# A change to a kernel

A Trainium2 kernel in raw Bass. Each change is traced through the code before it is run; then its result is given, and at the end why.

## The inputs

From the reference program:

~~~python
D_MODEL = 2048
BATCH = 1
SEQ = 256
DEPTH = 1
N_MIXERS = 3
HEAD_DIM = 64
N_HEADS = D_MODEL // HEAD_DIM
BRANCH = N_HEADS * HEAD_DIM
N_KV_A = N_HEADS // 8
KV_A = N_KV_A * HEAD_DIM
WINDOW = 128
BLOCK = 128
NORM_EPS = 1e-6
NEG = -1e30
A_COLS = BRANCH + 2 * KV_A + BRANCH
B_COLS = 4 * BRANCH
C_COLS = 4 * BRANCH + N_HEADS
HEAD_DIM_2 = 128
MOBA_HEADS = 8
MOBA_BLOCK = 256
MOBA_TOPK = 3
DSA_HEADS = 8
IDX_HEADS = 16
IDX_DIM = 64
DSA_TOPK_MAX = 256
D_FF = 4 * D_MODEL
ROPE_THETA = 10000.0
Q_CHUNK = 32
RMS_EPS = 1e-6
MOBA_W = MOBA_HEADS * HEAD_DIM_2
DSA_W = DSA_HEADS * HEAD_DIM_2
IN_SIZES = (3 * MOBA_W, 3 * DSA_W, IDX_HEADS * IDX_DIM, IDX_DIM, IDX_HEADS, D_MODEL, D_MODEL)
D_IN = 3 * MOBA_W + 3 * DSA_W + IDX_HEADS * IDX_DIM + IDX_DIM + IDX_HEADS + 2 * D_MODEL
_drawn_inputs = setup_inputs
def setup_inputs(seed=0):
    out = dict(first_inputs(seed))
    for name, value in second_inputs(seed + 1).items():
        if name != "x":
            out[name + "_2"] = value
    return out
def setup_inputs(seed=0):
    import zlib
    import numpy as np
    out = dict(_drawn_inputs(seed))
    spreads = {}
    factors = {'g_post': 2.715,
     'g_pre_mix_2': 2.948,
     'g_post_mix_2': 65.128,
     'g_pre_ffn_2': 69.134,
     'g_post_ffn_2': 120.921}
    for name, (base, spread) in spreads.items():
        noise = np.random.default_rng([zlib.crc32(name.encode()), seed]).standard_normal(out[name].shape)
        drawn = base * np.exp(spread * noise) if base else spread * noise
        out[name] = __import__('jax').numpy.asarray(drawn.astype(out[name].dtype))
    for name, factor in factors.items():
        out[name] = (out[name] * factor).astype(out[name].dtype)
    return out
~~~

## The kernel

This version passes the check below. Parts that the changes do not touch are left out, as marked.

~~~python
from contextlib import ExitStack
import numpy as np
import concourse.bass as bass
from concourse import mybir
F32 = mybir.dt.float32
F32R = mybir.dt.float32r
ALU = mybir.AluOpType
ACT = mybir.ActivationFunctionType
AX = mybir.AxisListType
P = 128
D = 2048
SEQ = 256
T = SEQ // P
KT = D // P
CH = 512
KG = 2
UNIT = KG * CH
SLOTS = 4
UPT = KT // KG
# ... lines 20 to 23 left out
HEADS_A = 32
DH_A = 64
KV_A = 4
GROUP_A = HEADS_A // KV_A
KV_COLS = KV_A * DH_A
WINDOW = 128
MASK_W = P + SEQ
# ... lines 31 to 42 left out
SCALE_A = DH_A ** -0.5
# ... lines 44 to 48 left out
PICKED = -3.0e38
# ... lines 50 to 54 left out
CHUNKS = D // CH
STEPS = (2, 3, 4, 5, 6, 7, 8, 9, 10, 11)
SLOT_SUMS, SLOT_GATE, SLOT_TURN = 10, 12, 14
STEPS_LAST = (2, 3, 4, 5, 6, 7, 8, 9, 10, 10)
SUMS_LAST, GATE_LAST, TURN_LAST = 10, 10, 12
ADA_FIRST, ADA_AHEAD = 64, 2
INDEX_AT = {2: (0, 1), 3: (2, 3), 4: (4, 5, 6, 7), 5: (8, 9), 6: (10, 11, 12, 13), 7: (14, 15)}
C_ID = 0
C_ONE = C_ID + P
C_DIST = C_ONE + P
# ... lines 65 to 94 left out
def two_block_kernel(nc, x_in, w_in_a, w_out_a, w_ada, w_in_2, w_moba, w_dsa, w_o, w_ff1, w_ff2,
                     b_ada, g_post, g_post_mix, g_post_ffn, sinks, vecs_in, consts_in, out):
    ctx = ExitStack()
    with ctx:
        def sb(name, shape, dt=F32, on=ctx):
            return on.enter_context(nc.sbuf_tensor(name, shape, dt))
# ... lines 101 to 117 left out
        pre_shift = sb("pre_shift", [P, KT])
# ... lines 119 to 130 left out
        with ExitStack() as a:
# ... lines 132 to 139 left out
            bias1 = sb("bias1", [P, 2, MASK_W], on=a)
# ... lines 141 to 143 left out
            slope_cur = sb("slope_cur", [P, GROUP_A], on=a)
# ... lines 145 to 192 left out
        dist8 = consts[:, C_DIST:C_DIST + MASK_W]
        causal = consts[:, C_CAUSAL:C_CAUSAL + MASK_W]
        ones = consts[:, C_ONE:C_ONE + P]
        banks = [ctx.enter_context(nc.psum_tensor(f"bank{n}", [P, CH], F32)) for n in range(8)]
        PAIR_A, PAIR_B = 0, 1
        pair = [banks[0:2], banks[2:4]]
        SCORES, TURNED, OUTS = 4, 6, 7
# ... lines 200 to 206 left out
        evicted = [[sem(f"evicted_{'ab'[p]}{t}") for t in range(T)] for p in range(2)]
# ... lines 208 to 223 left out
        mod_columns = sem("mod_columns")
        mod_ready = sem("mod_ready")
# ... lines 226 to 248 left out
        heads_cur = sem("heads_cur")
        sink_scaled = sem("sink_scaled")
        bias_ready = sem("bias_ready")
        s1_ready = sem("s1_ready")
        s1_seen = sem("s1_seen")
        s1_masked = sem("s1_masked")
# ... lines 255 to 304 left out
        SUMS_GATE = (0, 4)
        GATE_UNITS = (96, 192)
        ADA_OUT = (range(4, 8), range(1, 8), range(0, 5))
        ADA_WO = (range(1, 7), range(1, 7), range(0, 4))
# ... lines 309 to 318 stand in the diff
        LAST_BANKS = [(t, half * KG + c) for t in range(T) for half in range(2) for c in range(KG)]
        w_a = w_in_a.rearrange("(k p) n -> p k n", p=P)
        w_oa = w_out_a.rearrange("(k p) n -> p k n", p=P)
        w_2 = w_in_2.rearrange("(k p) n -> p k n", p=P)
# ... lines 323 to 340 left out
        def _(sp):
# ... lines 342 to 346 left out
            def load_chunk(turn, w, col):
                for s in range(UPT):
                    load(turn, s, w[:, KG * s:KG * s + KG, bass.ds(col, CH)])
            def load_pair(turn, col):
                for s in range(UPT):
                    w, k = (w_m, s) if s < UPT // 2 else (w_d, s - UPT // 2)
                    load(turn, s, w[:, KG * k:KG * k + KG, bass.ds(col, CH)])
# ... lines 354 to 357 left out
            for s in range(UPT):
# ... lines 359 to 362 left out
                load(TURN_KV, s, w_a[:, KG * s:KG * s + KG, D:D + CH], s < SLOTS)
# ... lines 364 to 371 left out
            for s in range(2 * UPT):
                k = KG * (s // 2)
                col, cols = (COL_QI + CH, CH) if s % 2 else (COL_KI, KI_COLS)
                load(TURN_KI, s, w_2[:, k:k + KG, col:col + cols])
# ... lines 376 to 401 left out
        def _(pool):
            def init_acc(acc, part, n):
                pool.memset(acc[:, :], 0.0).then_inc(acc_zero, 1)
                pool.wait_ge(acc_zero, n + 1)
                pool.dma_start(acc[0:1, :], b_ada[:, part * D:(part + 1) * D]).then_inc(acc_init[n], 16)
# ... lines 407 to 416 left out
                load_ada(m + n, n % 4, part, k + n // 2, n % 2, 4, isinstance(m, int) and m + n < 4)
            def load_group(i, n):
                if n < 4 or n >= 12:
# ... lines 420 to 438 stand in the diff
                    pool.wait_ge(sum_rows, n)
                pool.tensor_tensor(sum_lo[:, :], part, sum_hi[:, n % 2, :].bitcast(F32), ALU.subtract)\
                    .then_inc(sum_lo_ready, 1)
# ... lines 442 to 445 left out
            for n in range(UPT):
                load_first(0, n, SC1, 0)
            pool.wait_ge(consts_loaded, 16)
# ... lines 449 to 463 stand in the diff
            load_gain(1, g_post_mix)
            with pool.Fori(0, 4) as g:
                load_tiles(g * 8 + 64, GT1, g * 4)
# ... lines 467 to 470 left out
            pool.wait_ge(gain_ready, 4)
            init_acc(acc_a, SC2, 4)
            with pool.Fori(0, CHUNKS - 1) as c:
# ... lines 474 to 480 stand in the diff
            with pool.Fori(0, 8) as it:
                load_tiles(it * 4 + 160, GT2, it * 2, 2)
            for q in range(4):
                rest_of_sum(SUMS_GATE[1] + q, gate_quarter(q))
        @block.scalar
        def _(act):
            def split(turn, s, first=False):
# ... lines 488 to 491 left out
                act.activation(used(w_hi, turn, s), used(raw, turn, s), ACT.Copy).then_inc(hi_ready, 1)
# ... lines 493 to 502 left out
                act.activation(x_rstd[:, :], x_sq[:, :], ACT.Sqrt).then_inc(x_root, 1)
            def norm_row(r):
                act.wait_ge(rstd_spread, r)
# ... lines 506 to 512 stand in the diff
                    src = norm_tmp[:, s % 2, kk * SEQ:(kk + 1) * SEQ]
                    if r:
                        ins = act.activation(h_hi[:, k, :], src, ACT.Identity, bias=pre_shift[:, k:k + 1])
                    else:
                        ins = act.activation(h_hi[:, k, :], src, ACT.Copy)
                    ins.then_inc(n_rounded, 1)
# ... lines 519 to 528 left out
            def load_sqrt():
                act.activation(root_one[:, :], ones[:, 0:1], ACT.Sqrt)
            def round_sum(n, part, units):
                act.wait_ge(ada_done, units)
                if n >= 2:
                    act.wait_ge(sum_rows, n - 1)
                act.activation(sum_hi[:, n % 2, :], part, ACT.Copy).then_inc(sum_hi_ready, 1)
# ... lines 536 to 540 left out
            def residual_turn(r, turn, p, chunk, n, scratch, y):
                for s in range(TILE_FROM + 1):
# ... lines 543 to 552 left out
            def round_h(src, s):
                act.activation(h_hi[:, KG * s:KG * s + KG, :], src[:, KG * s:KG * s + KG, :], ACT.Copy)\
# ... lines 555 to 560 left out
            def square_y(p, t, turn, chunk, n, col, scratch):
                chunk_result(t, turn, chunk)
                act.wait_ge(y_squared, n)
                act.activation(scratch[:, :], pair[p][t][:, :], ACT.Square, accum_out=y_sq[:, t, col:col + 1])\
# ... lines 565 to 570 left out
            act.activation(ones_r[:, :], ones, ACT.Copy).then_inc(ones_ready, 1)
            act.wait_ge(vecs_loaded, 16)
            act.activation(cond[:, :], vecs[:, V_C:V_C + KT], ACT.Sigmoid).then_inc(cond_sig, 1)
# ... lines 574 to 578 left out
            for t in range(T):
                chunk_result(t, TURN_KV, 0)
                kv = pair[PAIR_A][t][:, :]
                act.activation(q1_tok[:, t, :].rearrange("p (h r d) -> p h r d", h=KV_A, r=2),
                               kv[:, 0:KV_COLS].rearrange("p (h d) -> p h d", h=KV_A).unsqueeze(2)
                               .to_broadcast([P, KV_A, 2, DH_A]), ACT.Copy, scale=x_rstd[:, t:t + 1]).then_inc(kv_tok, 1)
                act.activation(v1[:, t, :], kv[:, KV_COLS:2 * KV_COLS], ACT.Copy, scale=x_rstd[:, t:t + 1])\
                    .then_inc(evicted[PAIR_A][t], 1)
            def keep_q1(turn):
                for t in range(T):
                    chunk_result(t, turn, turn)
                    act.activation(q1_tok[:, t, :], pair[PAIR_B][t][:, :], ACT.Copy, scale=x_rstd[:, t:t + 1])\
                        .then_inc(evicted[PAIR_B][t], 1)
            def turn_q1(i):
                act.wait_ge(k1_ready, T)
                for t in range(T):
                    act.wait_ge(evicted[PAIR_A][t], 1)
                    act.wait_ge(q1_turned, i * T + t + 1)
                    act.activation(q1_t[:, :, t * P:t * P + P], two(banks[TURNED + t][:, :], 4), ACT.Copy)\
                        .then_inc(q1_t_ready, 1)
                act.activation(k1_cur[:, :], k1_t[:, bass.ds(i, 1), :], ACT.Copy).then_inc(kv_cur_ready, 1)
                act.activation(v1_cur[:, :, :], v1[:, :, bass.ds(i * DH_A, DH_A)], ACT.Copy).then_inc(kv_cur_ready, 1)
# ... lines 601 to 607 stand in the diff
                                   accum_out=l_cur[:, k, 0:1])
                    act.activation(s1[:, k % 2, P:MASK_W], s1[:, k % 2, P:MASK_W], ACT.Exp, bias=neg_cur[:, k, 1:2],
                                   scale=SCALE_A, accum_out=l_cur[:, k, 1:2]).then_inc(p1_ready, 1)
                if 1 <= k <= GROUP_A:
                    act.wait_ge(p1_turned, i * GROUP_A + k + 2)
                    act.activation(p1_t[:, (k - 1) % 2, :], banks[TURNED][:, 0:MASK_W], ACT.Copy)\
# ... lines 614 to 619 left out
            def z_sigmoid(c, turn):
                for t in range(T):
                    chunk_result(t, turn, turn)
                    act.wait_ge(og_turned, c * T + t + 1)
# ... lines 624 to 629 stand in the diff
                    if at == n:
                        attn1(i, k)
                if n == sums:
                    sink_share(i)
# ... lines 634 to 636 left out
            for s in range(UPT):
                split(TURN_Q, s + AHEAD)
                if s == 3:
                    for t in range(T):
                        act.wait_ge(k1_turned, t + 1)
                        act.activation(k1_t[:, :, t * P:t * P + P], two(banks[TURNED + t][:, :], KV_A), ACT.Copy)\
                            .then_inc(k1_ready, 1)
            keep_q1(TURN_Q)
            with act.Fori(0, CHUNKS - 1) as i:
                for s in range(UPT):
                    split(i * 2 + TURN_ZQ, s + AHEAD)
                    attn1_slot(i, s, STEPS, SLOT_SUMS, SLOT_GATE)
                for s in range(UPT):
                    split(i * 2 + TURN_ZQ + 1, s + AHEAD)
                    attn1_slot(i, UPT + s, STEPS, SLOT_SUMS, SLOT_GATE)
                keep_q1(i * 2 + TURN_ZQ + 1)
            last = CHUNKS - 1
            for s in range(UPT):
                split(TURN_Z_LAST, s + AHEAD)
                attn1_slot(last, s, STEPS_LAST, SUMS_LAST, GATE_LAST)
# ... lines 657 to 661 left out
            for s in range(UPT):
                split(TURN_OUT, s + AHEAD)
                attn1_slot(last, UPT + s, STEPS_LAST, SUMS_LAST, GATE_LAST)
# ... lines 665 to 677 left out
            def keep_turned(count, dst, heads=4):
                for t in range(T):
                    act.wait_ge(i_turned, count + t + 1)
                    act.activation(dst[:, :, t * P:t * P + P], two(banks[TURNED + t][:, 0:heads * P], heads), ACT.Copy)\
                        .then_inc(i_t_ready, 1)
            def index_relu(h):
# ... lines 684 to 686 left out
                act.activation(s2[:, h % 2, :], index_bank(h)[:, 0:MASK_W], ACT.Relu).then_inc(i_relu, 1)
            ki_t = v2[:, 0:1, 0:SEQ]
            norm_turn(1, TURN_QI)
            for s in range(2 * UPT):
# ... lines 691 to 693 left out
                if s == 2 * UPT - 2:
                    act.wait_ge(mm_done, unit_of(TURN_KI, s) + 1)
                    act.activation(v2[0:KI_COLS, 1, 0:SEQ], pair[PAIR_B][0][0:KI_COLS, 0:SEQ], ACT.Copy)\
                        .then_inc(ki_copied, 1)
                    for t in range(T):
                        act.sem_inc(evicted[PAIR_B][t], 1)
            def keep_qk(n, dst):
                for t in range(T):
                    act.wait_ge(qk_turned, n * T + t + 1)
                    act.activation(dst[:, :, t * P:t * P + P], two(banks[TURNED + t][:, :], 4), ACT.Copy)\
                        .then_inc(qk_ready, 1)
            def attn2(g, k):
                if 1 <= k <= 4:
                    act.wait_ge(p2_turned, g * 4 + k)
                    act.activation(p2_t[:, :], banks[TURNED][:, 0:MASK_W], ACT.Copy).then_inc(p2_t_ready, 1)
                if k < 4:
                    act.wait_ge(neg2_ready, g * 4 + k + 1)
                    act.activation(s2[:, k % 2, 0:P], s2[:, k % 2, 0:P], ACT.Exp, bias=m2[:, k % 2, 0:1], scale=SCALE_2,
                                   accum_out=l2[:, k % 2, 0:1])
                    act.activation(s2[:, k % 2, P:MASK_W], s2[:, k % 2, P:MASK_W], ACT.Exp, bias=m2[:, k % 2, 1:2],
                                   scale=SCALE_2, accum_out=l2[:, k % 2, 1:2]).then_inc(p2_ready, 1)
# ... lines 715 to 718 left out
            def group_rest(g):
# ... lines 720 to 727 left out
                for t in range(T):
                    chunk_result(t, g * 3 + TURN_GRP + 2, g * 3 + TURN_GRP + 2)
                    act.activation(v2[:, t, :], pair[PAIR_B][t][:, :], ACT.Copy).then_inc(evicted[PAIR_B][t], 1)
# ... lines 731 to 747 left out
            def keep_gate(n, c, turn, chunk):
                dst = (gate_a, gate_b)[n]
                for t in range(T):
                    chunk_result(t, turn, chunk)
                    act.wait_ge(y_tok_ready, c * T + t + 1)
                    act.activation(dst[:, t, :], pair[n][t][:, :], ACT.Sigmoid).then_inc(evicted[n][t], 1)
# ... lines 754 to 796 left out
            def relu(p, c, turn):
                for t in range(T):
                    chunk_result(t, turn, c + CHUNK_FF1)
                    act.wait_ge(f_turned, c * T + t + 1)
                    act.activation(f_tok[:, t, :], pair[p][t][:, :], ACT.Relu).then_inc(evicted[p][t], 1)
# ... lines 802 to 819 left out
            for s in range(UPT):
                split(TURN_FF2 - 1, s + AHEAD)
                if s == 3:
                    for t in range(T):
                        act.wait_ge(f_t_ready[t], 1)
                    act.wait_ge(mm_done, (TURN_FF2 - 1) * UPT + 4 // KG)
# ... lines 826 to 830 left out
            relu(PAIR_B, 15, TURN_FF1 + 15)
# ... lines 832 to 852 left out
            for n, (t, c) in enumerate(LAST_BANKS):
                act.wait_ge(y_last, n // KG + 1)
# ... lines 855 to 860 left out
        def _(dve):
# ... lines 862 to 866 left out
            def add_ada(m, slot, acc, k, half, loads):
# ... lines 868 to 870 left out
                part = acc[:, half * (D // 2):(half + 1) * (D // 2)]
                dve.scalar_tensor_tensor(part, ada_slot(slot), cond[:, bass.ds(k, 1)], part, ALU.mult, ALU.add)\
                    .then_inc(ada_done, 1)
            def ada(m, n, acc, k):
                add_ada(m + n, n % 2, acc, k, n % 2, (m + n - n % 2 - ADA_FIRST // 2) * 8 + 16)
            def ada_first(m, n, acc, k):
                add_ada(m + n, n % 4, acc, k, n % 2, (m + n - n % 4) * 4 + 16)
            def y_stats(r, t, squares):
# ... lines 879 to 882 left out
                dve.tensor_scalar(y_var[:, t:t + 1], y_var[:, t:t + 1], 1.0 / D, EPS, ALU.mult, ALU.add)\
                    .then_inc(y_stat, 1)
            def add_residual(r, t, y):
# ... lines 886 to 889 left out
                for c in range(CHUNKS):
                    piece = x[:, t, c * CH:(c + 1) * CH]
                    dve.scalar_tensor_tensor(piece, y[:, t, c * CH:(c + 1) * CH], y_rstd[:, t:t + 1], piece,
                                             ALU.mult, ALU.add).then_inc(x_new, 1)
            def residual_turn(r, turn, p, uses, y):
                for s in range(TILE_FROM + 1):
                    split(turn, s + AHEAD)
                for t in range(T):
                    y_stats(r, t, (r * CHUNKS - 1) * T + t + 2)
                    scale_y(p, t, (r * CHUNKS - 1) * T + t + 2, CHUNKS - 1, y)
                    for q in (PAIR_A, PAIR_B):
                        dve.wait_ge(evicted[q][t], uses[q])
# ... lines 902 to 909 stand in the diff
            def norm_stats(r):
                dve.wait_ge(x_squared, T * CHUNKS * (r + 1))
                dve.tensor_reduce(x_sq[:, :], x_sq_part[:, :, :], AX.X, ALU.add).then_inc(x_stat, 1)
                dve.wait_ge(x_stat, X_STATS[r] + 1)
                dve.tensor_scalar(x_sq[:, :], x_sq[:, :], 1.0 / D, EPS, ALU.mult, ALU.add).then_inc(x_stat, 1)
                dve.wait_ge(x_root, r + 1)
                dve.reciprocal(x_rstd[:, :], x_rstd[:, :]).then_inc(x_stat, 1)
                if r == 0:
                    return
                dve.wait_ge(x_stat, X_STATS[r] + 3)
                for t in range(T):
                    ins = dve.tensor_scalar(rstd_diag[:, t, :], ident, x_rstd[:, t:t + 1], None, ALU.mult)
                ins.then_inc(x_stat, 1)
            def norm_scale(r, s, gain):
# ... lines 924 to 928 left out
                for kk in range(KG):
                    k = KG * s + kk
                    cols = slice(kk * SEQ, (kk + 1) * SEQ)
                    src = banks[SCORES + s % 4][:, cols]
                    if r:
                        ins = dve.scalar_tensor_tensor(norm_tmp[:, s % 2, cols], src, gain[:, k:k + 1], rstd_row[:, :],
                                                       ALU.mult, ALU.mult)
                    else:
                        ins = dve.tensor_scalar(norm_tmp[:, s % 2, cols], src, gain[:, k:k + 1], None, ALU.mult)
                    ins.then_inc(n_scaled, 1)
            def norm_lo(r, s):
                for kk in range(KG):
                    k = KG * s + kk
                    dve.wait_ge(n_rounded, KT * r + k + 1)
                    src = norm_tmp[:, s % 2, kk * SEQ:(kk + 1) * SEQ]
                    hi = h_hi[:, k, :].bitcast(F32)
                    if r:
                        ins = dve.scalar_tensor_tensor(h_lo[:, k, :], src, pre_shift[:, k:k + 1], hi, ALU.add,
                                                       ALU.subtract)
                    else:
                        ins = dve.tensor_tensor(h_lo[:, k, :], src, hi, ALU.subtract)
                ins.then_inc(h_lo_ready, 1)
# ... lines 951 to 953 left out
                norm_scale(r, 1, gain)
                norm_lo(r, 1)
                norm_scale(r, 2, gain)
# ... lines 957 to 962 stand in the diff
                        norm_lo(r, s + 2)
            def low_h(src, s, done):
                dve.wait_ge(h_hi_ready, done + s + 1)
# ... lines 966 to 976 stand in the diff
                part = post_gain[:, q * CH:(q + 1) * CH]
                dve.tensor_tensor(part, banks[bank][:, :], part, ALU.mult).then_inc(gain_ready, 1)
            def chunk_result(t, turn, chunk):
# ... lines 980 to 983 left out
            def scale_y(p, t, n, col, y):
                dve.wait_ge(y_squared, n)
                dve.tensor_tensor(y[:, t, col * CH:(col + 1) * CH], pair[p][t][:, :],
                                  post_gain[:, col * CH:(col + 1) * CH], ALU.mult).then_inc(evicted[p][t], 1)
            dve.sem_inc(s1_masked, 2)
# ... lines 989 to 992 left out
            dve.tensor_tensor(cond[:, :], cond[:, :], vecs[:, V_C:V_C + KT], ALU.mult).then_inc(cond_ready, 1)
            dve.wait_ge(ident_loaded, 16)
            for s in range(AHEAD):
                norm_scale(0, s, vecs[:, V_PRE:V_PRE + KT])
# ... lines 997 to 999 left out
            norm_turn(0, TURN_KV, vecs[:, V_PRE:V_PRE + KT])
            norm_stats(0)
# ... lines 1002 to 1006 left out
            dve.tensor_scalar(sink_sc[:, :], sink[:, :], 1.0 / SCALE_A, None, ALU.mult).then_inc(sink_scaled, 1)
            dve.wait_ge(consts_loaded, 16)
            dve.wait_ge(sink_scaled, 1)
            def set_heads(i):
                dve.tensor_copy(slope_cur[:, :], consts[:, bass.ds(i * GROUP_A + C_SLOPE, GROUP_A)])
                dve.tensor_copy(sink_raw_cur[:, :], sink[:, bass.ds(i * GROUP_A, GROUP_A)])
                dve.tensor_copy(sink_cur[:, :], sink_sc[:, bass.ds(i * GROUP_A, GROUP_A)]).then_inc(heads_cur, 1)
            def attn1_scores(i, j):
                h = i * GROUP_A + j
                dve.wait_ge(bias_ready, h + 1)
                dve.wait_ge(s1_ready, h + 1)
                dve.wait_ge(p1_turned, h + 1)
                if j == 0:
                    dve.wait_ge(heads_cur, i + 1)
                dve.sem_inc(s1_seen, 1)
                for t, (c0, c1) in enumerate(((0, P), (P, MASK_W))):
                    ins = dve.tensor_tensor_reduce(s1[:, j % 2, c0:c1], banks[SCORES + j % 2][:, c0:c1],
                                                   bias1[:, j % 2, c0:c1], 1.0, LOWEST, ALU.add, ALU.max,
                                                   m1[:, j % 2, t:t + 1])
                ins.then_inc(s1_masked, 1)
                dve.wait_ge(s1_masked, h + 3)
                dve.tensor_scalar(neg_cur[:, j, :], m1[:, j % 2, :], sink_cur[:, j:j + 1], -SCALE_A, ALU.max, ALU.mult)\
                    .then_inc(neg1_ready, 1)
            def sums1(i):
                dve.wait_ge(p1_ready, i * GROUP_A + GROUP_A)
                dve.tensor_tensor(sink_e[:, :, :], neg_cur[:, :, :],
                                  sink_raw_cur[:, :].unsqueeze(2).to_broadcast([P, GROUP_A, T]), ALU.add)\
                    .then_inc(l1_step, 1)
            def gate_z(i):
                for t in range(T):
                    dve.wait_ge(z_sig, i * T + t + 1)
                    dve.scalar_tensor_tensor(z_silu[:, t, :], pair[PAIR_A][t][:, :], x_rstd[:, t:t + 1], z_silu[:, t, :],
                                             ALU.mult, ALU.mult).then_inc(evicted[PAIR_A][t], 1)
            def gate_o(i):
# ... lines 1041 to 1046 left out
                for t in range(T):
                    dve.wait_ge(evicted[PAIR_A][t], i + 2)
                    part = z_silu[:, t, :].rearrange("p (j d) -> p j d", d=DH_A)
                    inv = l_cur[:, :, t:t + 1].to_broadcast([P, GROUP_A, DH_A])
                    dve.tensor_tensor(part, part, inv, ALU.mult).then_inc(o_gated, 1)
            def gate_turned(i):
                dve.wait_ge(o1_kept, i * 2 + 3)
                for t in range(T):
                    tokens = slice(t * P, (t + 1) * P)
                    dve.wait_ge(og_turned, i * T + T + t + 1)
                    dve.tensor_tensor(o_gated_t[:, bass.ds(i * 4, 4), tokens], two(banks[TURNED + t][:, :], 4),
                                      o_t[:, :, tokens], ALU.mult).then_inc(og_ready, 1)
            def attn1_slot(i, n, steps, sums, gate, turn):
# ... lines 1060 to 1109 left out
            def rope(src, dst, stepped, use, t, n, heads, half, cos0, sin0, copies=1):
# ... lines 1111 to 1122 left out
                for r in range(2):
                    ins = dve.tensor_tensor(rb[:, :, r, :], xin[:, :, 1 - r, :], wide(sin), ALU.mult)
                ins.then_inc(stepped, 1)
                dve.wait_ge(stepped, use + 1)
                rows = dst.rearrange("p (h r d) -> p h r d", h=heads * copies, r=2)
                for c in range(copies):
                    for r in range(2):
                        ins = dve.tensor_tensor(rows[:, c * heads:(c + 1) * heads, r, :], ra[:, :, r, :], rb[:, :, r, :],
                                                (ALU.subtract, ALU.add)[r])
                ins.then_inc(rot_ready, 1)
            def index_add(h):
# ... lines 1134 to 1136 left out
                for t, (c0, c1) in enumerate(((0, P), (P, MASK_W))):
                    base = (score if h else causal)[:, c0:c1]
                    ins = dve.scalar_tensor_tensor(score[:, c0:c1], s2[:, h % 2, c0:c1], w_idx[:, t, h:h + 1], base,
                                                   ALU.mult, ALU.add)
                ins.then_inc(i_added, 1)
            def top_round(r):
                if r:
                    dve.wait_ge(top_step, 2 * r)
                for t, (c0, c1) in enumerate(((0, P), (P, MASK_W))):
                    ins = dve.max(top8[:, t, :], score[:, c0:c1])
                ins.then_inc(top_step, 1)
                dve.wait_ge(top_step, 2 * r + 1)
                for t, (c0, c1) in enumerate(((0, P), (P, MASK_W))):
                    ins = dve.match_replace(score[:, c0:c1], top8[:, t, :], score[:, c0:c1], PICKED)
                ins.then_inc(top_step, 1)
# ... lines 1152 to 1185 left out
            def attn2_scores(g, k):
                h = g * 4 + k
                if k < 4:
# ... lines 1189 to 1192 left out
                    for t, (c0, c1) in enumerate(((0, P), (P, MASK_W))):
                        ins = dve.tensor_tensor_reduce(s2[:, k % 2, c0:c1], banks[SCORES + k % 2][:, c0:c1],
                                                       mask_cur[:, c0:c1], 1.0, LOWEST, ALU.add, ALU.max,
                                                       m2[:, k % 2, t:t + 1])
                    ins.then_inc(s2_masked, 1)
                    dve.wait_ge(s2_masked, h + 1)
                    dve.tensor_scalar(m2[:, k % 2, :], m2[:, k % 2, :], -SCALE_2, None, ALU.mult).then_inc(neg2_ready, 1)
# ... lines 1200 to 1245 left out
            dve.tensor_scalar(score[:, :], score[:, :], PICKED_BELOW, MASKED, ALU.is_gt, ALU.mult).then_inc(mask_ready, 1)
# ... lines 1247 to 1260 left out
            def gate_ya(c):
                for t in range(T):
                    dve.wait_ge(y_turned, c * T + t + 1)
                    dve.wait_ge(evicted[PAIR_A][t], c * 2 + 14)
# ... lines 1265 to 1267 left out
                    dve.tensor_tensor(y_tok[:, t, :], pair[PAIR_A][t][:, :], gate_a[:, t, :], ALU.mult)\
                        .then_inc(evicted[PAIR_A][t], 1)
            def gate_y(c):
                for t in range(T):
                    chunk_result(t, c * 3 + TURN_YAB, c * 4 + CHUNK_YAB + 1)
                    dve.wait_ge(evicted[PAIR_B][t], c * 2 + 16)
                    dve.tensor_tensor(gate_b[:, t, :], pair[PAIR_B][t][:, :], gate_b[:, t, :], ALU.mult)\
                        .then_inc(evicted[PAIR_B][t], 1)
                for t in range(T):
                    dve.wait_ge(evicted[PAIR_A][t], c * 2 + 15)
                    dve.wait_ge(evicted[PAIR_B][t], c * 2 + 17)
# ... lines 1279 to 1314 left out
            def square(p, use):
                for t in range(T):
                    dve.wait_ge(evicted[p][t], use + 1)
                    dve.tensor_tensor(f_tok[:, t, :], f_tok[:, t, :], f_tok[:, t, :], ALU.mult).then_inc(f_sq, 1)
# ... lines 1319 to 1350 left out
            square(PAIR_B, 32)
# ... lines 1352 to 1372 left out
            for n, (t, c) in enumerate(LAST_BANKS):
# ... lines 1374 to 1376 left out
                dve.tensor_tensor(y2[:, t, c * CH:(c + 1) * CH], banks[t * CHUNKS + c][:, :],
                                  post_gain[:, c * CH:(c + 1) * CH], ALU.mult).then_inc(y_scaled, 1)
# ... lines 1379 to 1382 left out
        def _(pe):
# ... lines 1384 to 1387 left out
            def unit_tile(s, t, hi, lo, k0, p, first, last, cols=CH):
                for kk in range(KG):
                    w = slice(kk * CH, kk * CH + cols)
                    mm = three(pair[p][t][:, 0:cols], hi[:, k0 + kk, t * P:(t + 1) * P],
                               lo[:, k0 + kk, t * P:(t + 1) * P], w_hi[:, s % SLOTS, w], w_lo[:, s % SLOTS, w],
                               first and kk == 0, last and kk == KG - 1)
                return mm
            def unit(turn, s, hi, lo, k0, p, use, first, last, cols=CH):
                pe.wait_ge(lo_ready, unit_of(turn, s) + 1)
                for t in range(T):
                    if first and not (isinstance(use, int) and use == 0):
                        pe.wait_ge(evicted[p][t], use)
                    mm = unit_tile(s, t, hi, lo, k0, p, first, last, cols)
                    if last and t == 0:
                        mm.then_inc(front_done, 1)
                mm.then_inc(mm_done, 1)
            def chunk_unit(turn, s, p, use, h=None, cols=CH):
# ... lines 1405 to 1425 stand in the diff
                            pe.wait_ge(lo_ready, unit_of(turn, s) + 1)
                        mm = unit_tile(s, t, h_hi, h_lo, KG * s, p, False, s == UPT - 1)
                        if t == 0 and s == UPT - 1:
                            mm.then_inc(front_done, 1)
                        elif t:
                            mm.then_inc(mm_done, 1)
            def turn_rows(src, t, n, dst, ready):
                for b in range(n):
                    ins = pe.transpose(dst[:, b * P:(b + 1) * P], src[:, t, b * P:(b + 1) * P], ident)
                ins.then_inc(ready, 1)
            def norm_turned(r, s):
                if r:
                    pe.wait_ge(x_new, ((r - 1) * T + 1) * CHUNKS + KG * s * P // CH + 1)
                else:
                    pe.wait_ge(x_loaded[KG * s * P // CH], 16)
                if s >= 4:
                    pe.wait_ge(n_scaled, KT * r + KG * (s - 3))
                for kk in range(KG):
                    for t in range(T):
                        k = KG * s + kk
                        ins = pe.transpose(banks[SCORES + s % 4][:, kk * SEQ + t * P:kk * SEQ + (t + 1) * P],
                                           x[:, t, k * P:(k + 1) * P], ident)
                ins.then_inc(n_turned, 1)
# ... lines 1449 to 1463 stand in the diff
                        norm_turned(r, s + ahead)
            def rows(n, bank):
                pe.wait_ge(sum_hi_ready, n + 1)
                pe.matmul(banks[bank][:, :], ones_r[:, :], sum_hi[:, n % 2, :], start=True, stop=False)
                pe.wait_ge(sum_lo_ready, n + 1)
                pe.matmul(banks[bank][:, :], ones_r[:, :], sum_lo[:, :], start=False, stop=True)\
# ... lines 1470 to 1476 left out
            for s in range(UPT):
                chunk_unit(TURN_Q, s, PAIR_B, 0)
# ... lines 1479 to 1482 left out
            def turn_q1(i):
                pe.wait_ge(og_ready, i * T + T)
                for t in range(T):
                    pe.wait_ge(evicted[PAIR_B][t], i + 1)
                    turn_rows(q1_tok, t, 4, banks[TURNED + t], q1_turned)
            def scores1_pair(i, k):
# ... lines 1489 to 1491 left out
                pe.wait_ge(s1_masked, i * GROUP_A + k + 2)
# ... lines 1493 to 1496 left out
                for n, lane in enumerate(lanes):
                    pe.matmul(banks[SCORES + n][:, P:MASK_W], q1_t[lane, k // 2, P:SEQ], k1_cur[lane, :],
                              start=True, stop=True).then_inc(s1_ready, 1)
            def outs1_pair(i, j):
# ... lines 1501 to 1507 left out
                for n, lane in enumerate(lanes):
                    ins = pe.matmul(banks[OUTS][lane, at + P:at + SEQ], v1_cur[:, 1, :], p1_t[:, n, SEQ:MASK_W],
                                    start=False, stop=True)
                if j % 4 == 2:
                    ins.then_inc(o1_ready, 1)
            def attn1(i, k):
                if k < GROUP_A and k % 2 == 0:
                    scores1_pair(i, k)
                if k >= 2:
                    pe.wait_ge(p1_t_ready, i * GROUP_A + k - 1)
                if k >= 3 and k % 2:
                    outs1_pair(i, k - 3)
                if 1 <= k <= GROUP_A:
                    pe.wait_ge(p1_ready, i * GROUP_A + k)
                    for b in range(3):
                        ins = pe.transpose(banks[TURNED][:, b * P:(b + 1) * P],
                                           s1[:, (k - 1) % 2, b * P:(b + 1) * P], ident)
                    ins.then_inc(p1_turned, 1)
# ... lines 1526 to 1530 left out
            def attn1_slot(i, n, steps, turn):
                if n == 1:
                    turn_q1(i)
                for k, at in enumerate(steps):
# ... lines 1535 to 1539 left out
            with pe.Fori(0, CHUNKS - 1) as i:
                for s in range(UPT):
                    chunk_unit(i * 2 + TURN_ZQ, s, PAIR_A, i + 1)
                    attn1_slot(i, s, STEPS, SLOT_TURN)
                for s in range(UPT):
                    chunk_unit(i * 2 + TURN_ZQ + 1, s, PAIR_B, i + 1)
                    attn1_slot(i, UPT + s, STEPS, SLOT_TURN)
# ... lines 1547 to 1561 left out
            def index_pair(h):
                if h == 2:
                    for t in range(T):
                        pe.wait_ge(evicted[PAIR_A][t], 9)
# ... lines 1566 to 1576 left out
            def key_unit(s):
                pe.wait_ge(lo_ready, unit_of(TURN_KI, s) + 1)
                if s == 0:
                    pe.wait_ge(evicted[PAIR_B][0], 6)
# ... lines 1581 to 1606 left out
            def attn2(g, k):
                h = g * 4 + k
                if k < 4:
                    if k == 0:
                        pe.wait_ge(qk_ready, (g + 1) * 2 * T)
                        for t in range(T):
                            pe.wait_ge(evicted[PAIR_B][t], g * 2 + 9)
                    bank = banks[SCORES + k % 2]
# ... lines 1615 to 1624 left out
                if 1 <= k <= 4:
                    pe.wait_ge(p2_normed, h)
                    for b in range(3):
                        ins = pe.transpose(banks[TURNED][:, b * P:(b + 1) * P], s2[:, (k - 1) % 2, b * P:(b + 1) * P],
                                           ident)
                    ins.then_inc(p2_turned, 1)
# ... lines 1631 to 1728 left out
            for t in range(T):
                pe.wait_ge(evicted[PAIR_A][t], 31)
# ... lines 1731 to 1734 left out
            for t in range(T):
                pe.wait_ge(evicted[PAIR_B][t], 33)
# ... lines 1737 to 1758 left out
def kernel(x, g_pre, g_post, w_in_a, w_out_a, sinks_a, w_in_b, w_out_b, w_in_c, b_f_c, w_out_c, c_2,
# ... lines 1760 to 1763 left out
    def columns(v):
# ... lines 1765 to 1791 left out
~~~

## The check

Each version is built for the chip and then run in the instruction-level simulator with its race detector on. The run must end, and the outputs must be finite and agree with the reference within bounds. A version can fail by a data race, a semaphore race, a deadlock, NaN or inf, wrong values, a read of memory that it has not written, or a refusal by the build. The simulator fills memory that was never written with NaN and refuses most reads of bytes that still belong to an earlier tile.

## Change 1, to the kernel above

~~~diff
--- before.py
+++ after.py
@@ -309,10 +309,12 @@
         ADA_OUT_UNITS = [(n, s) for n, slots in enumerate(ADA_OUT) for s in slots]
         ADA_WO_UNITS = [(n, s) for n, slots in enumerate(ADA_WO) for s in slots]
         TILE_FROM = UPT - SLOTS
-        MOD_IN_TURN = (range(0, 6), range(6, 12), range(12, 18))
-        MOD_AFTER = range(18, 2 * KT)
+        MOD_IN_TURN = 3
+        MOD_IN_GAPS = (range(3, 15), range(15, 24), range(24, 2 * KT))
+        MOD_READ = 8
         def mod_bank(r):
             return pair[PAIR_B if r == 1 else PAIR_A][1]
+        rest_bank = pair[PAIR_B][1]
         def gate_quarter(q):
             return acc_a[:, q * CH:(q + 1) * CH]
         X_STATS = (0, 3, 7)
@@ -420,19 +422,11 @@
                     load_first(i * 12 + 8, n, SH1, i * 2 + (2 - 6 if n >= 12 else 0))
                 else:
                     load_first(i * 12 + 8, n, SC1, i * 4 + 2)
-            def bias(i, j):
-                pool.wait_ge(s1_masked, i * GROUP_A + j + 1)
-                pool.tensor_tensor(bias1[:, j % 2, :], dist8, slope_cur[:, j:j + 1].to_broadcast([P, MASK_W]), ALU.mult)\
-                    .then_inc(bias_ready, 1)
             def load_gain(n, g):
                 pool.dma_start(post_gain[:, :], g.partition_broadcast(P)).then_inc(gain_loaded[n], 16)
-            def ada_and_bias(i, units, steps):
-                for n in range(2 * UPT):
-                    if n - 4 in units:
-                        load_group(i, n - 4 + ADA_AHEAD)
-                    for j in range(GROUP_A):
-                        if steps[j] == n + 1:
-                            bias(i, j)
+            def load_ahead(i, units):
+                for n in units:
+                    load_group(i, n + ADA_AHEAD)
             def rest_of_sum(n, part):
                 pool.wait_ge(sum_hi_ready, n + 1)
                 if n:
@@ -449,15 +443,13 @@
             for n in range(ADA_AHEAD):
                 load_group(0, n)
             with pool.Fori(0, CHUNKS - 1) as i:
-                pool.wait_ge(heads_cur, i + 1)
-                ada_and_bias(i, range(12), STEPS)
-            pool.wait_ge(heads_cur, CHUNKS)
-            ada_and_bias(CHUNKS - 1, range(4 - ADA_AHEAD), STEPS_LAST)
+                load_ahead(i, range(12))
+            load_ahead(CHUNKS - 1, range(4 - ADA_AHEAD))
             pool.wait_ge(h_lo_ready, H_NORM0 + UPT)
             load_gain(0, g_post)
             for n in range(2 * UPT):
                 load_first(48, n, SH1, 8)
-            pool.wait_ge(mod_ready, 1)
+            pool.wait_ge(mod_ready, 2)
             init_acc(acc_a, GT1, 2)
             init_acc(acc_b, SH2, 3)
             pool.wait_ge(h_lo_ready, H_NORM1 + UPT)
@@ -474,7 +466,7 @@
                 load_tiles(c * 12 + 104, SC2, c * 2, 2)
                 load_tiles(c * 12 + 108, SH2, c * 4 + 4, 4)
             load_tiles(140, SC2, 6, 10)
-            pool.wait_ge(mod_ready, 2)
+            pool.wait_ge(mod_ready, 4)
             init_acc(acc_a, GT2, 5)
             pool.wait_ge(h_lo_ready, H_NORM2 + UPT)
             load_gain(2, g_post_ffn)
@@ -506,7 +498,9 @@
                 act.activation(rstd_row[:, :], pair[PAIR_B][0][:, 0:SEQ], ACT.Copy).then_inc(rstd_row_ready, 1)
             def norm_hi(r, s):
                 if r and s == 0:
-                    act.wait_ge(mod_ready, r)
+                    act.wait_ge(mod_ready, 2 * r - 1)
+                if r and KG * s == 8:
+                    act.wait_ge(mod_ready, 2 * r)
                 for kk in range(KG):
                     k = KG * s + kk
                     act.wait_ge(n_scaled, KT * r + k + 1)
@@ -601,7 +595,14 @@
             def attn1_out(i, b):
                 act.wait_ge(o1_ready, i * 2 + b + 1)
                 act.activation(o_t[:, 2 * b:2 * b + 2, :], two(banks[OUTS][:, :]), ACT.Copy).then_inc(o1_kept, 1)
+            def bias(i, j):
+                if j == 0:
+                    act.wait_ge(heads_cur, i + 1)
+                act.wait_ge(s1_masked, i * GROUP_A + j + 1)
+                act.activation(bias1[:, j % 2, :], dist8, ACT.Copy, scale=slope_cur[:, j:j + 1]).then_inc(bias_ready, 1)
             def attn1(i, k):
+                if k + 1 < GROUP_A:
+                    bias(i, k + 1)
                 if k < GROUP_A:
                     act.wait_ge(neg1_ready, i * GROUP_A + k + 1)
                     act.activation(s1[:, k % 2, 0:P], s1[:, k % 2, 0:P], ACT.Exp, bias=neg_cur[:, k, 0:1], scale=SCALE_A,
@@ -624,6 +625,8 @@
                     act.activation(z_silu[:, t, :], pair[PAIR_A][t][:, :], ACT.Sigmoid, scale=x_rstd[:, t:t + 1])\
                         .then_inc(z_sig, 1)
             def attn1_slot(i, n, steps, sums, gate):
+                if n == 0:
+                    bias(i, 0)
                 if n == 1:
                     turn_q1(i)
                 for k, at in enumerate(steps):
@@ -902,8 +905,8 @@
                     add_residual(r, t, y)
                     if t == 0:
                         split(turn, UPT)
+                norm_stats(r)
                 read_mod(r)
-                norm_stats(r)
                 split(turn, UPT + 1)
                 norm_first(r, pre_gain)
                 split(turn, UPT + 2)
@@ -957,6 +960,8 @@
             def norm_turn(r, turn, gain):
                 for s in range(UPT):
                     split(turn, s + AHEAD)
+                    if r and s == 0:
+                        read_rest(r)
                     if s + 3 < UPT:
                         norm_scale(r, s + 3, gain)
                     if s + 2 < UPT:
@@ -966,11 +971,16 @@
                 dve.tensor_tensor(h_lo[:, KG * s:KG * s + KG, :], src[:, KG * s:KG * s + KG, :],
                                   h_hi[:, KG * s:KG * s + KG, :].bitcast(F32), ALU.subtract).then_inc(h_lo_ready, 1)
             def read_mod(r):
-                dve.wait_ge(mod_columns, r)
+                dve.wait_ge(mod_columns, 2 * r - 1)
                 gain = (V_MIX, V_FFN)[r - 1]
-                dve.tensor_copy(pre_shift[:, :], mod_bank(r)[:, KT:2 * KT])
+                dve.tensor_copy(pre_shift[:, 0:MOD_READ], mod_bank(r)[:, KT:KT + MOD_READ])
                 dve.scalar_tensor_tensor(pre_gain[:, :], mod_bank(r)[:, 0:KT], 1.0, vecs[:, gain:gain + KT], ALU.add,
                                          ALU.mult).then_inc(mod_ready, 1)
+                dve.wait_ge(mod_ready, 2 * r - 1)
+            def read_rest(r):
+                dve.wait_ge(mod_columns, 2 * r)
+                dve.tensor_copy(pre_shift[:, MOD_READ:KT], rest_bank[:, KT + MOD_READ:2 * KT]).then_inc(mod_ready, 1)
+                dve.wait_ge(mod_ready, 2 * r)
             def gate_gain(n, q, bank):
                 dve.wait_ge(gain_loaded[n + 1], 16)
                 dve.wait_ge(sum_rows, SUMS_GATE[n] + q + 1)
@@ -1405,21 +1415,18 @@
                 if h is not None:
                     pe.wait_ge(h_lo_ready, h + s + 1)
                 unit(turn, s, h_hi, h_lo, KG * s, p, use, s == 0, s == UPT - 1, cols)
-            def mod_sums(r, columns):
+            def mod_sums(bank, columns):
                 for c in columns:
                     acc, k = (acc_a, acc_b)[c // KT], c % KT
-                    ins = pe.matmul(mod_bank(r)[:, c:c + 1], acc[:, k * P:(k + 1) * P], ones[:, 0:1],
-                                    start=True, stop=True)
-                if c == 2 * KT - 1:
-                    ins.then_inc(mod_columns, 1)
+                    ins = pe.matmul(bank[:, c:c + P], acc[:, k * P:(k + 1) * P], ones, start=True, stop=True)
+                return ins
             def residual_turn(r, turn, p, use):
                 for s in range(TILE_FROM):
                     chunk_unit(turn, s, p, use)
-                    if s == 1:
+                    if s == TILE_FROM - 1:
                         pe.wait_ge(ada_done, MOD_UNITS[r])
                         pe.wait_ge(evicted[PAIR_B if r == 1 else PAIR_A][1], (6, 23)[r - 1])
-                    if s:
-                        mod_sums(r, MOD_IN_TURN[s - 1])
+                        mod_sums(mod_bank(r), range(MOD_IN_TURN))
                 for t in range(T):
                     for s in range(TILE_FROM, UPT):
                         if t == 0:
@@ -1449,15 +1456,19 @@
             def norm_turn(r, turn, p, use, h):
                 ahead = 4 if r else 3
                 if r:
-                    mod_sums(r, MOD_AFTER)
+                    mod_sums(mod_bank(r), MOD_IN_GAPS[0])
                 for s in range(ahead):
                     norm_turned(r, s)
                 if r:
+                    mod_sums(mod_bank(r), MOD_IN_GAPS[1]).then_inc(mod_columns, 1)
                     pe.wait_ge(x_stat, X_STATS[r] + 4)
                     for t in range(T):
                         ins = pe.matmul(pair[PAIR_B][0][:, t * P:(t + 1) * P], ones, rstd_diag[:, t, :],
                                         start=True, stop=True)
                     ins.then_inc(rstd_spread, 1)
+                    pe.wait_ge(mod_ready, 2 * r - 1)
+                    pe.wait_ge(evicted[PAIR_B][1], (6, 25)[r - 1])
+                    mod_sums(rest_bank, MOD_IN_GAPS[2]).then_inc(mod_columns, 1)
                 for s in range(UPT):
                     chunk_unit(turn, s, p, use, h)
                     if s + ahead < UPT:
~~~

### Trace

1. Hunks, in order.
   - Constants: `MOD_IN_TURN = 3`, `MOD_IN_GAPS` covers columns 3-14, 15-23 and 24-31, `MOD_READ = 8`, and `rest_bank` is `pair[PAIR_B][1]` (bank 3).
   - Pool: `bias` is removed with its waits on `s1_masked` and `heads_cur`. `ada_and_bias` becomes `load_ahead`. The `mod_ready` waits go from 1, 2 to 2, 4.
   - Scalar `norm_hi`: waits `mod_ready` at 2r-1 for k=0 and at 2r for k=8.
   - Scalar: new `bias`, called at slot 0 and at the head of `attn1`; it touches `bias1`, `slope_cur`, `dist8`, `bias_ready`.
   - Vector: `norm_stats` moves before `read_mod`. `read_mod` copies 8 shift columns, and `read_rest` copies the other 8.
   - PE: `mod_sums` now writes 128 columns from c. The sums are spread over the residual turn and the norm turn.

2. Do the wide matmuls leave right values? `bank[:, c:c + P]` with `start=True, stop=True`: matmul 0 writes 0-127, matmul 1 writes 1-128, matmul 23 writes 23-150. Column c is last written by matmul c, because each later one starts above it. The Trainium skill (TensorE) states that matmuls start and complete in program order, so the later overwrite lands later. The top is 31+128 = 159 of 512 columns, inside one bank. `ones` is [P,128] fp32, and the product with `acc[:, k*P:(k+1)*P]` gives the partition sum in every column, so the values hold.

3. Are all columns formed? 0-2 in the residual turn, 3-14 and 15-23 in the norm turn, 24-31 into `rest_bank`. `read_mod` takes 0-15 for the gain and 16-23 into `pre_shift[:, 0:8]`. `read_rest` takes `KT + MOD_READ` = 24 to 31 into `pre_shift[:, 8:16]`. All 16 shifts have a writer.

4. Bank conflicts, r=1. `mod_bank(1)` is bank 3, also `rest_bank`. PE writes 24-151 there only after `pe.wait_ge(mod_ready, 2 * r - 1)`, that is, after Vector's read of 0-31 has incremented. `read_rest` waits `mod_columns` 2, attached to the last rest matmul. The spread of `x_rstd` uses `pair[PAIR_B][0]`, another bank. `key_unit` waits on `evicted[PAIR_B][0]`, and Scalar copies its result from `pair[PAIR_B][0]`, so it is not in bank 3 either.

5. Bank conflicts, r=2. `mod_bank(2)` is bank 1, and `rest_bank` is bank 3, last used by the residual chunk. Is 25 the right eviction count? `square(PAIR_B, 32)` waits for 33 after the last of 16 FF1 chunks, eight of them on pair B, so 25 precedes FF1. `gate_y` at c=3 waits for 17+6 = 23 on B, and two output chunks give 25. The increment comes from `scale_y`, which first waits `y_squared`, so Scalar's read is covered too. Vector performs it in `residual_turn` before `norm_stats`, so PE's wait can be met. For pair A, `gate_y` reaches 21 and two output chunks give 23, the value of the existing wait.

6. Could a later chunk overwrite bank 1 or 3 before its read? PE passes the `mod_ready` 2r-1 wait before `chunk_unit`, which closes bank 1. For bank 3, `read_rest` sits in `norm_turn` at s=0, ahead of `norm_lo(2)`. PE's units s≥2 wait on `h_lo_ready`, so a following turn on pair B comes after the read.

7. Cycle among PE, Vector and Scalar? PE runs gap 0, four `norm_turned`, gap 1 (`mod_columns` 2r-1), then waits `x_stat`. Vector runs `norm_stats` without needing the columns, then `read_mod` gets its columns and raises `mod_ready` to 2r-1. PE spreads `x_rstd`, sees `mod_ready` and forms the rest. Vector's `norm_first` needs Scalar's `rstd_row` and `norm_hi` for units 0 and 1, which need only 2r-1. Then `read_rest` raises 2r. Scalar's 2r wait is at k=8, unit 4; Vector reaches `read_rest` before needing unit 4. No cycle appears.

8. Readers of the new shift halves. Units 0-3 use `pre_shift` 0-7, and `norm_lo` for k≥8 runs after `read_rest`, which itself waits `mod_ready` 2r. The wait also covers the same-engine read after write; `read_mod` has the matching wait for `pre_gain`.

9. Pool's accumulators: `init_acc(acc_a, GT1, 2)` clears `acc_a`, then `acc_b`, after `mod_ready` 2. That count follows the last rest matmul, which reads `acc_b`. For r=2 the wait is 4, likewise. The `ada_done` wait moves from s=1 to s=3, still ahead of the first sum.

10. Bias on Scalar: operand rules. `ACT.Copy` with `scale=slope_cur[:, j:j+1]` is an SBUF per-partition operand, as in `keep_q1`. The product is fp32. `dist8` loading is ordered: Vector waits `consts_loaded` before `set_heads`, and Scalar waits `heads_cur`.

11. Overwrite of `bias1[:, j % 2]`. `s1_masked` starts at 2 through `sem_inc`. Head h raises it to h+3. Bias h waits h+1, the count after head h-2, the previous user of that half. For h=0 and 1 the initial 2 suffices; for h=7 the wait is 8, head 5 done; for h=31 it is 32, head 29 done.

12. Order of the bias against the scores. `attn1(i, k)` first makes bias k+1, waiting for head k-1; Scalar already waited `neg1_ready` of k-1 in the preceding step, so that wait is satisfied. Bias k is therefore issued before Scalar waits for `neg1_ready` of k. Bias 0 comes at slot 0, bias 1 at slot 2. All eight biases are issued per trip, matching `bias_ready` h+1. The last trip runs slot 0 in `TURN_Z_LAST`, with the same counts.

13. Does bias 0 hang on `heads_cur`? It needs `set_heads(i)` on Vector before any Vector work that needs Scalar past slot 0. The calls lie in left-out lines. Scalar's split at s=0 is issued before the bias, so a call before the loop, at slot 0 or late in the prior trip is served. A call only at slot 1 after its split would block. The printed lines do not decide this.

14. `slope_cur` overwritten early? The new Scalar reads finish before `attn1_scores(i, 7)` passes its `bias_ready` wait, the same protection as with Pool's reads. `sink_raw_cur` must also survive to `sums1`, so the next `set_heads` comes late.

15. Removed Pool waits. `load_ahead` issues groups 2-13 per trip and 2-3 at the end, the same as before. Slot reuse must rest on the waits in `load_ada`, partly left out. `load_gain(0)` keeps its `h_lo_ready` wait.

16. Weighing: no printed line shows a race, cycle or missing column. The riskiest new access is the rest matmul into bank 3, closed by `pe.wait_ge(evicted[PAIR_B][1], (6, 25)[r - 1])` and the `mod_ready` wait. The unseen place of `set_heads` leaves some chance of a hang. The forecast is a pass.

Verdict before the run: it passes the check (chance of passing: 77 in 100).

### Result

The version passed the check. It also gave the right result on a Trainium2 chip.

## Why change 1 passed

A near version failed with a data race:

~~~text
PsumBankConflict: PSUM bank conflict (core 0): PE WRITE(bank3) and the earlier DVE READ(bank3) both use PSUM bank 3, partitions 0-31, and nothing orders them: the earlier instruction is DVE instruction #451 and engine PE is only synchronized with DVE instructions through #449.
Prior Instruction I-4848 : DVE TensorScalarPtr out=[dt.float32@pre_gain_set:[[16, 128], [1, 16]]] in=[dt.float32@bank3_set:[[512, 128], [1, 16]], 1, dt.float32@vecs_set+16:[[64, 128], [1, 16]]] op0=AluOpType.add reverse0=False op1=AluOpType.mult reverse1=False apply_transpose=False is_tensor_scalar_addr=False is_scalar_tensor_tensor=True is_tensor_tensor_scan=False negate_second_output=False  update:S[mod_ready]++1
[cut]
~~~

From that version to this one (the hunks that bear on the fault; 5 others are left out):

~~~diff
--- before.py
+++ after.py
@@ -1466,5 +1467,7 @@
                                         start=True, stop=True)
                     ins.then_inc(rstd_spread, 1)
-                    mod_sums(r, MOD_IN_GAPS[2]).then_inc(mod_columns, 1)
+                    pe.wait_ge(mod_ready, 2 * r - 1)
+                    pe.wait_ge(evicted[PAIR_B][1], (6, 25)[r - 1])
+                    mod_sums(rest_bank, MOD_IN_GAPS[2]).then_inc(mod_columns, 1)
                 for s in range(UPT):
                     chunk_unit(turn, s, p, use, h)
~~~

The riskiest place is bank 3 in the norm turn with r=1. `mod_bank(1)` and `rest_bank` are both `pair[PAIR_B][1]`. PE forms the first 24 columns there, Vector reads them in `read_mod`, and PE then writes columns 24 to 31, each matmul 128 wide. Separate columns do not help: the Trainium skill (PSUM) states that two engines must not be in one bank and quadrant at once, so the PE write must wait for the Vector read to finish.

The line that does this is `pe.wait_ge(mod_ready, 2 * r - 1)`: the gain instruction, `read_mod`'s last read of the bank, increments `mod_ready`.

The near version had no such wait. Its last printed wait on Vector was `x_stat` at `X_STATS[r] + 4`, met by the second `rstd_diag` write. `norm_stats` now runs before `read_mod`, so the next two Vector instructions are the `pre_shift` copy and the gain. That fits the message: PE was synchronized through #449, and #451 writes `pre_gain` from bank3. #449 is therefore likely that `rstd_diag` write. For r=1 `rest_bank` names the same bank as before, so the added wait alone cures this pair. For r=2 the rest moves to bank 3, guarded by the `evicted[PAIR_B][1]` wait at 25.

The trace in hindsight. The forecast was right. Step 4 decided it: it found the shared bank 3 and the `mod_ready` wait at 2r-1 that stands before the rest matmuls; step 7 showed that this wait closes no cycle. Two ranges in step 4 are wrong, without effect on its conclusion: the rest matmuls write columns 24 to 158, not 24-151, since the last starts at 31 and is 128 wide, and Vector's two reads in `read_mod`, the last of which raises `mod_ready` to 2r-1, cover columns 0 to 23, not 0-31. No other printed step fails. Recounted: counts 25 and 23 in step 5, h+1 against h+3 in step 11, and columns 24 to 31 in step 3 all hold.

Step 13 rested on the unprinted calls of `set_heads`; the result settles that nothing hangs there. Step 14's claim that the next `set_heads` comes late, and step 15's slot reuse in `load_ada`, also leaned on unprinted lines; the run reported no race in either.

To carry over. When a sum in PSUM is split so that one part is read while PE forms the rest in the same bank, check that PE's wait covers the last read of the first part, as the wait for the semaphore on that read does here; a wait on an earlier instruction of the reading engine does not cover it, and neither do separate columns.
